# A change to a kernel

A Trainium2 kernel in raw Bass. Each change is traced through the code before it is run; then its result is given, and at the end why.

## The inputs

From the reference program:

~~~python
D_MODEL = 1024
BATCH = 1
SEQ = 256
DEPTH = 2
CHUNK = 64
Q_BLOCK = 128
LN_EPS = 1e-5
SB_HEADS = 8
SB_HEAD_DIM = 64
SB_WIDTH = SB_HEADS * SB_HEAD_DIM
RET_HEADS = 4
RET_HEAD_DIM = 128
RET_WIDTH = RET_HEADS * RET_HEAD_DIM
EVEN_IN = 3 * SB_WIDTH + 4 * RET_WIDTH
EVEN_MIX = SB_WIDTH + RET_WIDTH
DIFF_HEADS = 8
DIFF_HEAD_DIM = 64
DIFF_V_DIM = 2 * DIFF_HEAD_DIM
DIFF_QK = DIFF_HEADS * 2 * DIFF_HEAD_DIM
DIFF_VW = DIFF_HEADS * DIFF_V_DIM
ODD_IN = 2 * DIFF_QK + DIFF_VW
N_GROUPS = 4
EXPERTS_PER_GROUP = 8
N_EXPERTS = N_GROUPS * EXPERTS_PER_GROUP
TOP_K = 2
EXPERT_FF = 512
MOE_BLOCK = 128
N_EVEN = (DEPTH + 1) // 2
N_ODD = DEPTH // 2
GRID_W = 64
CTX_LEN = 256
N_MIXERS = 4
EPS = 1e-6
ROPE_THETA = 10000.0
NEG_INF = -1e30
HEAD_DIM = 64
D_FF = -(-(8 * D_MODEL) // (3 * 256)) * 256
SWA_HEADS = D_MODEL // HEAD_DIM
SWA_KV_HEADS = 4
SWA_WINDOW = 128
NA_HEADS = D_MODEL // HEAD_DIM
NA_KH = 8
NA_KW = 16
NA_QCB = 16
NA_SLAB = 2 * NA_KW
MLA_HEADS = 16
MLA_NOPE = 64
def setup_inputs(seed=0):
    out = dict(first_inputs(seed))
    for name, value in second_inputs(seed + 1).items():
        if name != "x":
            out[name + "_2"] = value
    return out
def setup_inputs(seed=0):
    import zlib
    import numpy as np
    out = dict(_drawn_inputs(seed))
    spreads = {}
    factors = {'b_ada': 2.813,
     'ret_gn_g': 8.0,
     'lambda_q1': 3.441,
     'lambda_k1': 5.108,
     'lambda_q2': 3.379,
     'lambda_k2': 4.735,
     'diff_subln_g': 8.0,
     'moe_b_group': 8.0,
     'moe_b_router': 5.877,
     'b_ada_2': 4.385,
     'g_mix_2': 8.0,
     'g_ffn_2': 2.67,
     'swa_g_q_2': 8.0,
     'swa_g_k_2': 8.0,
     'swa_sink_2': 8.0,
     'na_g_q_2': 8.0,
     'na_g_k_2': 8.0,
     'na_rpb_2': 8.0}
    for name, (base, spread) in spreads.items():
        noise = np.random.default_rng([zlib.crc32(name.encode()), seed]).standard_normal(out[name].shape)
        drawn = base * np.exp(spread * noise) if base else spread * noise
        out[name] = __import__('jax').numpy.asarray(drawn.astype(out[name].dtype))
    for name, factor in factors.items():
        out[name] = (out[name] * factor).astype(out[name].dtype)
    return out
~~~

## The kernel

This version passes the check below. Parts that the changes do not touch are left out, as marked.

~~~python
from contextlib import ExitStack
import numpy as np
import concourse.bass as bass
from concourse import mybir
F32 = mybir.dt.float32
I32 = mybir.dt.int32
ALU = mybir.AluOpType
ACT = mybir.ActivationFunctionType
AX_X = mybir.AxisListType.X
P = 128
D = 1024
KT = D // P
S = 256
# ... lines 14 to 20 left out
D_FF = 2816
FFT = D_FF // P
HQ, HKV = 16, 4
# ... lines 24 to 28 left out
RING = 12
SLOT = 2048
# ... lines 31 to 37 left out
PASSES = tuple(len(v) for v in PASS_RANKS)
# ... lines 39 to 54 left out
CONST = {}
# ... lines 56 to 63 left out
CONST_W = _at
X_BANKS, CTX_BANKS, ALL_BANKS = (0, 1, 2, 3, 4), (5, 6, 7), tuple(range(8))
# ... lines 66 to 75 stand in the diff
    steps += [("nrm", 0), ("nrm", 1), ("swap", 0)] + [("nrm", j) for j in range(2, 5)]
    steps += [("head", n) for n in range(HQ + 5)]
    steps += [("out", i) for i in range(8)] + [("sq", 1), ("rms", 1)]
    for c in range(CHUNKS):
        n = range(4 * c, min(4 * c + 4, FFT))
# ... lines 81 to 86 left out
COLS = {}
# ... lines 88 to 95 left out
def shape_constants():
# ... lines 97 to 149 left out
    half = 16
# ... lines 151 to 160 left out
def build(nc, a, out):
    ctx = ExitStack()
    with ctx:
        def sb(name, shape, dt=F32):
            return ctx.enter_context(nc.sbuf_tensor(name, shape, dt))
        def sem(name):
            return ctx.enter_context(nc.semaphore(name))
        ring = sb("ring", [P, RING, SLOT])
# ... lines 169 to 174 left out
        mod = sb("mod", [P, 4, 48, 2])
# ... lines 176 to 185 left out
        bank = [ctx.enter_context(nc.psum_tensor(f"bank{i}", [P, 512], F32)) for i in range(8)]
        def K(name):
            lo, hi = CONST[name]
            return const[:, lo:hi]
        def C(name, i=0, n=None):
            lo, hi = COLS[name]
# ... lines 192 to 194 left out
        after = first[:, 1920:2048]
# ... lines 196 to 200 left out
        def W(lo, *dims):
            n = int(np.prod(dims))
            v = work[:, lo:lo + n]
            if len(dims) == 1:
                return v
            names = "abcd"[:len(dims)]
            return v.rearrange(f"p ({' '.join(names)}) -> p {' '.join(names)}", **dict(zip(names, dims)))
        def X(lo, *dims):
            n = int(np.prod(dims))
            v = scratch[:, lo:lo + n]
            if len(dims) == 1:
                return v
            names = "abcd"[:len(dims)]
            return v.rearrange(f"p ({' '.join(names)}) -> p {' '.join(names)}", **dict(zip(names, dims)))
# ... lines 215 to 254 left out
        nq = W(0, 8, S)
# ... lines 256 to 261 stand in the diff
        hc = res[:, 1]
        uc = X(2048, KT, S)
        cq = u[:, 1]
        ck, cks, cv = ckv[:, 0:2], ckv[:, 2:4], ckv[:, 4:6]
        cz = [X(0, 512), X(512, 512), W(11520, 512), cq[:, 0:2].rearrange("p a s -> p (a s)")]
# ... lines 267 to 282 left out
        tile0, slot0 = {}, {}
        loads = []
        state = {"t": 0, "n": 0, "x": ALL_BANKS, "at": 0, "ctx": 0}
        per_pos = [0] * RING
        bank_of, nth, ahead = [], [], []
        last_in, used = [None] * 8, [0] * 8
        def new_tile(b):
            t = state["t"]
            bank_of.append(b)
            ahead.append(last_in[b])
            used[b] += 1
            nth.append(used[b])
            last_in[b] = t
            state["t"] += 1
            return t
        def x_banks(banks):
            state["x"], state["at"] = banks, 0
        def new_load(src, rel):
            r = state["n"] % RING
            per_pos[r] += 1
            loads.append((r, per_pos[r], src, rel))
            state["n"] += 1
        def job(name, tiles, sources=(), release=None):
            tile0[name] = state["t"]
            slot0[name] = len(loads)
            for _ in range(tiles):
                new_tile(state["x"][state["at"] % len(state["x"])])
                state["at"] += 1
            for i, src in enumerate(sources):
                by_tile = release is None or i == len(sources) - 1
                new_load(src, ("tile", state["t"] - 1) if by_tile else ("down", release + i + 1))
        def panel(w, g):
            return [w[g, half].rearrange("p (k n) -> p k n", n=512) for half in range(2)]
        ada_nth = {}
        def ada_jobs(L, g0, g1):
            w = a["w_ada"][L] if L < 2 else a["w_ada_2"][L - 2]
# ... lines 319 to 325 stand in the diff
                dot_nth[L, i] = len(dot_nth) + 1
                dot_at[L, i] = len(loads)
                new_load(w[i if L < 2 else i - 8].rearrange("p (k n) -> p k n", n=D), ("dots", dot_nth[L, i]))
# ... lines 329 to 332 left out
        def context_sources(kind, i):
# ... lines 334 to 341 left out
            if kind in ("gate", "up"):
                return pair("ctx_gate_up", (i + FFT * (kind == "up")) // 2)
# ... lines 344 to 350 stand in the diff
            if kind == "v3":
# ... lines 352 to 362 left out
        def ctx_jobs(*point):
            n = ctx_plan(*point)
            points[point], todo[:n] = todo[:n], []
            for kind, i in points[point]:
                if kind == "head":
                    if i < HQ:
                        ctx_tile("S", i)
# ... lines 370 to 372 left out
                        ctx_tile("T", i - 3)
                elif kind != "sq":
                    ctx_tile(kind, i)
                key, src = context_sources(kind, i)
# ... lines 377 to 381 left out
        def expert_jobs(l):
            moe_banks.append([last_in[b] for b in X_BANKS])
            for i, ranks in enumerate(PASS_RANKS[l]):
                ctx_jobs(l, i, "g")
                for ph in range(6):
                    phase_at[l, i, ph] = len(loads)
                    for rank in ranks:
                        new_load((l, rank, ph), ("phase", 6 * i + ph + 1))
                    ctx_jobs(l, i, ph)
                    if ph == 3:
                        ctx_jobs(l, i, "t")
# ... lines 393 to 402 stand in the diff
        job("adafin0a", 1)
        job("even.0", 4, panel(a["even_w_in"][0], 0))
        dot_jobs(0, 8, 12)
        job("even.1", 4, panel(a["even_w_in"][0], 1))
        dot_jobs(0, 12, 16)
# ... lines 408 to 486 left out
        for L in (2, 3):
# ... lines 488 to 513 left out
                if n >= 5 and n % 2:
                    job(f"aO{L}.{(n - 5) // 2}", 1)
# ... lines 516 to 525 stand in the diff
        NB = {2: 0, 3: 10}
        RMS_N = {2: (5, 6), 3: (7, 8)}
        U_N = {2: (8, 16), 3: (24, 32)}
# ... lines 529 to 531 left out
        def NT(L, i):
            if L == 2:
                return tile2["nrm", i]
            if i < 8:
                return tile0[f"in3.{2 + i // 4}"] + 2 * (i % 4) + 1
            return tile0[f"in3.{4 + (i - 8) // 4}"] + (1, 2, 4, 5)[i % 4]
        def IT(g, i):
# ... lines 539 to 547 stand in the diff
        moved = [sem(f"bank{i}_moved") for i in range(8)]
        loaded = [sem(f"slot{i}_loaded") for i in range(RING)]
        mloaded = [[sem(f"moe{l}_slot{i}_loaded") for i in range(RING)] for l in range(2)]
        down_used = sem("down_slot_used")
# ... lines 552 to 562 left out
        u_act, u_dve = sem("u_by_act"), sem("u_by_dve")
# ... lines 564 to 569 left out
        soft_z, soft_e, soft_p = sem("scores_shifted"), sem("exponentials_ready"), sem("probabilities_ready")
# ... lines 571 to 580 left out
        for l in range(2):
            moe.append({n: sem(f"moe{l}_{n}") for n in (
                "selected", "gathered", "xg_by_act", "xg_by_dve", "phase", "silu", "hidden", "turned", "turned_out",
                "y_by_act", "y_by_dve", "spread_ready", "scattered", "summed", "step")})
        chain_v, chain_a = sem("dve_step"), sem("act_step")
        chain_adac = sem("modulation_sums_turned")
        res_ready = sem("residual_complete")
# ... lines 588 to 593 stand in the diff
            "head_squares", "head_normed", "second_key_squares", "second_key_normed"))
        c_z, c_e, c_p = sem("ctx_maxima"), sem("ctx_exponentials"), sem("ctx_probabilities")
        def is_filled(eng, t):
            eng.wait_ge(filled[bank_of[t]], nth[t])
        def is_moved(eng, t):
            eng.wait_ge(moved[bank_of[t]], nth[t])
        def T(name, i=0):
            return tile0[name] + i
        def B(t):
            return bank[bank_of[t]]
        block = ctx.enter_context(nc.Block())
        @block.sync
        def _(sp):
            def expert_load(l, e, ph, r, landed):
                at = slice(e, e + 1) if isinstance(e, int) else bass.ds(e - 1, 1)
                if ph < 4:
                    w = a["moe_w1"] if ph < 2 else a["moe_w3"]
                    src = w[l, at, ph % 2].rearrange("a p (k n) -> p (a k) n", n=512)
                else:
                    src = a["moe_w2"][l, at, ph - 4].rearrange("a p (k n) -> p (a k) n", n=D)
                dst = ring[:, r, :].rearrange("p (k n) -> p k n", n=src.shape[2])
                sp.dma_start(dst, src).then_inc(landed, 16)
            def expert_id(at):
                return sp.value_load(info[0:1, at], min_val=1, max_val=N_EXPERTS)
            def left_over(l):
                m = moe[l]
                sp.wait_ge(info_done, 2 * l + 2)
                more = sp.value_load(info[0:1, 0:1], min_val=1, max_val=MAX_GROUPS)
                with sp.Fori(0, more) as i:
                    e = [expert_id(bass.ds(1 + RANKED + GRP * i + j, 1)) for j in range(GRP)]
                    for ph in range(6):
                        freed, first = 6 * PASSES[l] + ph - 2, 1
# ... lines 626 to 641 left out
            for n, (r, count, src, _) in enumerate(loads):
# ... lines 643 to 645 left out
                if behind:
                    l = behind[0]
                    sp.wait_ge(moe[l]["phase"], more * 6 + (6 * PASSES[l] - 2 + (n - moe_end[l]) // GRP))
                elif n >= RING:
# ... lines 650 to 654 left out
                    elif kind == "dots":
                        sp.wait_ge(dots_done, v)
                    elif kind == "phase":
                        sp.wait_ge(moe[loads[n - RING][2][0]]["phase"], v)
                    else:
                        sp.wait_ge(down_used, v)
                if isinstance(src, tuple):
                    l, rank, ph = src
                    if n == phase_at[l, 1 if l == 0 else 0, 0]:
                        sp.wait_ge(info_done, 2 * l + 1)
                    if l == 0 and rank < GRP:
                        held[rank] = FIXED[rank]
                    elif ph == 0:
                        held[rank] = expert_id(slice(1 + rank, 2 + rank))
                    expert_load(l, held[rank], ph, r, loaded[r])
# ... lines 670 to 677 stand in the diff
        def _(pe):
            def open_tile(t):
                if ahead[t] is not None:
                    is_moved(pe, ahead[t])
                return B(t)
            def mm(o, l, r, start=True, stop=True):
                return pe.matmul(o, l, r, start=start, stop=stop, skip_group_check=True)
            def slot(n):
                r, count, src, _ = loads[n]
                pe.wait_ge(loaded[r], 16 * count)
                return ring[:, r, :].rearrange("p (k n) -> p k n", n=src.shape[2])
            def panel_slots(name):
                n = slot0[name]
                s0, s1 = slot(n), slot(n + 1)
                return lambda k: (s0, s1)[k // 4][:, k % 4]
            def ada(L, g0, g1):
                pe.wait_ge(condrep_done, 1)
                for g in range(g0, g1):
# ... lines 696 to 701 left out
                    r.then_inc(filled[bank_of[t]], 1)
            def ada_sums(L, part):
# ... lines 704 to 707 left out
                lo = CONST["quad"][0]
# ... lines 709 to 712 left out
            def project(name, rhs, width, tiles=4, first_tile=0, w=None):
                w = w or panel_slots(name)
                for i in range(tiles):
                    t = T(name, first_tile + i)
                    b = open_tile(t)
                    for k in range(KT):
                        r = mm(b[:, 0:width], w(k)[:, P * i:P * i + P], rhs(k), start=k == 0, stop=k == KT - 1)
                    r.then_inc(filled[bank_of[t]], 1)
# ... lines 721 to 758 left out
                def rhs(k):
                    if k not in seen:
                        if k < U_DVE:
                            pe.wait_ge(u_dve, U_DVE * n + k + 1)
                        else:
                            pe.wait_ge(u_act, (KT - U_DVE) * n + k - U_DVE + 1)
                        seen.add(k)
                    return u[:, 0, k]
# ... lines 767 to 818 left out
                            one_tile(ctile["S", i], lambda o: [
                                (o[:, S * b:S * b + S], cq[at, i // 2, P * b:P * b + P], keys) for b in range(2)])
                        if i % 2 and i >= 5:
                            pair = (i - 5) // 2
                            is_moved(pe, ctile["T", 2 * pair])
                            is_moved(pe, ctile["T", 2 * pair + 1])
# ... lines 825 to 831 left out
                            t = ctile["T", v]
# ... lines 833 to 851 left out
                            is_moved(pe, ctile["up", 4 * c + f])
# ... lines 853 to 1069 left out
            def experts(l):
# ... lines 1071 to 1122 left out
                for i, ranks in enumerate(PASS_RANKS[l]):
                    experts = len(ranks)
                    def ranked(ph, j):
                        r, count = loads[phase_at[l, i, ph] + j][0:2]
# ... lines 1127 to 1141 left out
            def u_in(base):
                seen = set()
                def rhs(k):
                    if k not in seen:
                        pe.wait_ge(u_act, base + k + 1)
                        seen.add(k)
                    return u[:, 0, k]
                return rhs
# ... lines 1150 to 1152 left out
            def rotate(i):
                pe.wait_ge(nrm_q, i + 1)
                src = wq[:, i] if i < 8 else kx[:, i - 8]
                one_tile(RT(i), lambda o: [(o[:, 0:S], K("rot"), src)])
            def attention(L):
                for n in range(HQ + 4):
                    if n < HQ:
# ... lines 1160 to 1162 left out
                        for far in range(2):
                            for d in range(2):
                                at = slice(64 * d, 64 * d + 64)
                                kv = n // 2 // 2
                                if L == 2:
                                    q = wq[at, n // 2]
                                    own, kept = (kx, ck) if kv % 2 == d else (kxs, cks)
# ... lines 1170 to 1174 left out
                                if far:
                                    r.then_inc(filled[bank_of[tiles[d]]], 1)
                    if 2 <= n < HQ + 2:
                        v = n - 2
                        for d in range(2):
                            t = T(f"aT{L}.{v}", d)
                            z = zbuf[L][(2 * v + d) % 6]
                            pe.wait_ge(soft_p, SB0[L] + 2 * v + d + 1)
# ... lines 1183 to 1185 left out
                            r.then_inc(filled[bank_of[t]], 1)
# ... lines 1187 to 1201 left out
                                calls.append((o[64 * j:64 * j + 64, 0:S], val, pT[:, v % 4, kb], kb == 0, kb == 3))
                        one_tile(t, lambda o: calls)
# ... lines 1204 to 1227 stand in the diff
                    ctx("rms2a")
                ru = u_in(U_N[L][0])
# ... lines 1230 to 1294 left out
        def _(act):
            def f(o, i, func, **kw):
                return act.activation(o, i, func, **kw)
# ... lines 1298 to 1323 left out
            def copy_tile(t, o, width, func=ACT.Copy, **kw):
                is_filled(act, t)
                f(o, B(t)[:, 0:width], func, **kw).then_inc(moved[bank_of[t]], 1)
# ... lines 1327 to 1335 left out
                                is_moved(act, ctile["down", 4 * (CHUNKS - 1) + k // 2])
# ... lines 1337 to 1371 left out
                            t = ctile["S", i]
                            if i >= 4:
                                is_filled(act, ctile["T", i - 4])
# ... lines 1375 to 1385 left out
                            copy_tile(ctile["T", v], cpT[:, v % 2].rearrange("p a s -> p (a s)"), 512)
                    elif kind == "gate":
                        if i % 4 == 0 and i:
                            is_filled(act, ctile["down", i - 1])
# ... lines 1390 to 1473 left out
            def experts(l):
# ... lines 1475 to 1487 left out
                def one_pass(i, ctx):
# ... lines 1489 to 1495 left out
                    f(sil, bank[2][:, :], ACT.Silu).then_inc(m["silu"], 1)
# ... lines 1497 to 1500 left out
                    f(hidT.rearrange("p a b -> p (a b)"), bank[4][:, :], ACT.Copy).then_inc(m["turned_out"], 1)
# ... lines 1502 to 1504 left out
                    f(ysb[:, 0:512], bank[4][:, :], ACT.Copy).then_inc(m["y_by_act"], 1)
# ... lines 1506 to 1516 left out
            def rms(L, half, name):
                if half == 0 and L == 2:
                    act.wait_ge(x_act, 4 * KT)
                sqv = W(0, KT, S)
                for k in range(KT):
# ... lines 1522 to 1528 stand in the diff
                for k in range(KT):
                    cnt["cent"] += 1
                    act.wait_ge(cent_done, cnt["cent"])
                    f(u[:, 0, k], u[:, 0, k], ACT.Identity, bias=mod[:, L, 24 * half + k, 0:1]).then_inc(u_act, 1)
            def head_norms(L):
                def square(i):
                    if L == 3 and i < 8:
                        src = nq[:, i]
                        is_moved(act, T(f"in3.{i // 4}", i % 4))
                    elif L == 3:
                        src = nk[:, i - 8]
                        is_moved(act, IT(i // 4, i % 4))
                    else:
                        src = wq[:, i] if i < 8 else kx[:, i - 8]
# ... lines 1543 to 1545 left out
                    f(nsq(i), src, ACT.Square).then_inc(nsq_done, 1)
# ... lines 1547 to 1566 left out
            def attention(L):
                def exps(q):
                    h, qb = SEQ[q]
                    tS = T(f"aS{L}.{q // 2}", q % 2)
                    act.wait_ge(soft_z, SB0[L] + q + 1)
                    sm = tiny[:, 16 + 16 * (q % 4):32 + 16 * (q % 4)]
                    z = zbuf[L][q % 6]
                    f(z[:, S:2 * S], B(tS)[:, S:2 * S], ACT.Exp, bias=sm[:, 4:5],
                      accum_out=sm[:, 6:7]).then_inc(moved[bank_of[tS]], 1)
# ... lines 1576 to 1583 left out
                for n in range(HQ + 2):
                    for qb in range(2):
                        if n < HQ:
                            exps(2 * n + qb)
# ... lines 1588 to 1593 stand in the diff
                    ctx("rms2a")
                    head_norms(2)
                    copy_tile(T("kswap"), kxs.rearrange("p a s -> p (a s)"), 512)
                    spread(2)
                else:
                    for i in range(8):
                        copy_tile(T(f"in3.{i // 4}", i % 4), nq[:, i], S)
# ... lines 1601 to 1608 stand in the diff
            f(cond[:, :], cols[:, 0:24], ACT.Silu).then_inc(cond_done, 1)
            spread(0)
            act.wait_ge(loaded[loads[3][0]], 16)
            act.dma_start(const[:, 2 * P:CONST_W], a["const"][:, 2 * P:CONST_W]).then_inc(const_in, 16)
            act.wait_ge(loaded[loads[5][0]], 16)
# ... lines 1614 to 1623 left out
        def _(dve):
# ... lines 1625 to 1629 left out
            tt, ts, stt = dve.tensor_tensor, dve.tensor_scalar, dve.scalar_tensor_tensor
            def ada(L, g0, g1):
                for g in range(g0, g1):
# ... lines 1633 to 1636 left out
                    dve.transpose(adaT[:, :], B(t)[:, :]).then_inc(moved[bank_of[t]], 1)
# ... lines 1638 to 1656 left out
            def spread_ready(n):
                for i in range(2):
                    is_moved(dve, T(f"spread{n}", i))
            def dots(L, s0, s1):
                n = {0: 0, 1: 0 if s0 < 8 else 1, 3: 2}[L]
                for i in range(s0, s1):
                    r, count, _, _ = loads[dot_at[L, i]]
                    dve.wait_ge(loaded[r], 16 * count)
                    for c in range(2):
                        w = ring[:, r, D * c:D * c + D]
                        v = dve.tensor_tensor_reduce(out=w, in0=w, in1=spread_in[n], scale=1.0,
                                                     scalar=C("b_ada", 48 * L + 2 * i + c, 1), op0=ALU.mult, op1=ALU.add,
                                                     accum_out=mod[:, L, 2 * i + c, 0:1])
                    v.then_inc(dots_done, 1)
            def dots_ready(L, part):
                dve.wait_ge(dots_done, dot_nth[L, 7 if part == "a" else 23])
                scales(L, part)
# ... lines 1674 to 1692 left out
            def copy_tile(t, o, width):
                is_filled(dve, t)
                dve.tensor_copy(o, B(t)[:, 0:width]).then_inc(moved[bank_of[t]], 1)
# ... lines 1696 to 1723 left out
                            t = ctile["S", i]
# ... lines 1725 to 1745 left out
                                is_moved(dve, ctile["down", i - 4])
# ... lines 1747 to 2096 left out
            def experts(l):
# ... lines 2098 to 2114 left out
                def one_pass(i, ctx):
# ... lines 2116 to 2133 left out
                    tt(hid, sil, bank[3][:, :], ALU.mult).then_inc(m["hidden"], 1)
# ... lines 2135 to 2152 left out
                for k in range(KT):
                    stt(x[:, k], acc[:, k], mod[:, l, 40 + k, 0:1], x[:, k], ALU.mult, ALU.add).then_inc(res_ready, 1)
# ... lines 2155 to 2157 left out
            def rms(L, half, name):
                if half == 1:
                    for k in range(KT):
                        is_moved(dve, T(f"out{L}.{k // 4}", k % 4))
# ... lines 2162 to 2169 stand in the diff
                        ALU.mult).then_inc(cent_done, 1)
                cnt["cent"] += KT
            def add_second(L, names, gate):
                for k, t in enumerate(names):
                    is_filled(dve, t)
                    stt(x[:, k], B(t)[:, 0:S], mod[:, L, gate + k, 0:1], x[:, k], ALU.mult,
                        ALU.add).then_inc(moved[bank_of[t]], 1)
            def head_norms(L):
                def rotate(i):
# ... lines 2179 to 2182 left out
                    tt(w, B(t)[:, 0:S], rope[:, 256:512], ALU.mult).then_inc(moved[bank_of[t]], 1)
                    step(tt(v, v, rope[:, 0:256], ALU.mult))
                    tt(v, v, w, ALU.add).then_inc(nrm_done, 1)
                if L == 2:
                    dve.wait_ge(rope_in, 16)
                    for kind, i in steps2:
                        if kind == "nrm":
# ... lines 2190 to 2193 left out
                            stt(v, v, g, r, ALU.mult, ALU.mult).then_inc(nrm_q, 1)
# ... lines 2195 to 2209 left out
            def attention(L):
                def scalars(n):
                    return tiny[:, 16 + 32 * (n % 2):48 + 32 * (n % 2)].rearrange("p (d c) -> p d c", d=2)
                def shift(n):
# ... lines 2214 to 2239 left out
                    ts(sm[:, :, 4], sm[:, :, 1], -1.0, None, ALU.mult).then_inc(soft_z, 2)
                def norm(n):
                    sm = scalars(n)
                    dve.wait_ge(soft_e, SB0[L] + 2 * n + 2)
# ... lines 2244 to 2248 left out
                for n in range(HQ + 5):
# ... lines 2250 to 2252 left out
                        norm(n - 1)
# ... lines 2254 to 2279 stand in the diff
            experts(1)
# ... lines 2281 to 2283 left out
        def _(pool):
# ... lines 2285 to 2296 left out
            pool.dma_start(dist, a["first"][:, 1536:1920]).then_inc(dist_in, 16)
# ... lines 2298 to 2304 stand in the diff
                    pool.wait_ge(soft_z, SB0[3] + 4 * ((h - 4) // 2) + 3 + h % 2)
                for b in range(2):
                    src = bass.AP(rpb.tensor, h * 465 + (5 - b) * 31 + 15, [[HQ * 465 - 1, 64], [31, 6], [1, 64]])
                    pool.dma_start(btab[64 * b:64 * b + 64, h % 4], src).then_inc(bias_in[h % 4], 16)
# ... lines 2309 to 2311 left out
def lay_out(inputs):
# ... lines 2313 to 2320 left out
    def slots(v, n):
        lead, (rows_, width) = v.shape[:-2], v.shape[-2:]
        per = SLOT // n
        v = v.reshape(-1, rows_ // (per * P), per, P, width // n, n).transpose(0, 4, 1, 3, 2, 5)
        groups = (width // n,) if width > n else ()
        return np.ascontiguousarray(v).reshape(*lead, *groups, rows_ // (per * P), P, SLOT)
    def twice(v):
        return np.concatenate([v.reshape(-1, 1)] * 2)
    parts = [col(g["c"]), col(g["c_2"]), col(g["c_ctx_2"]), col(g["ln1_g"]), col(g["ln1_b"]), col(g["ln2_g"]),
# ... lines 2330 to 2336 left out
    arrays = {"cols": np.ascontiguousarray(np.concatenate(parts, 1)), "const": const, "first": first, "rope": rope}
    for name, key in (("x", "x"), ("ctx", "ctx_2")):
        arrays[name] = np.ascontiguousarray(g[key][0].T.reshape(KT, P, S).transpose(1, 0, 2))
    for name in _INS:
        arrays[name] = np.ascontiguousarray(g[name])
# ... lines 2342 to 2346 left out
    gu = g["w_gate_up_2"].reshape(2, D, 2, FFT, P)
    order = sorted(((gate_up(n, up), up, n) for n in range(FFT) for up in (0, 1)))
    g["w_gate_up_2"] = np.stack([gu[:, :, up, n] for _, up, n in order], 2).reshape(2, D, 2 * D_FF)
    def rows_of(w):
        n = w.shape[-1] // (2 * P)
        w = np.swapaxes(w, -1, -2).reshape(*w.shape[:-2], n, 2, P, D)
        return np.ascontiguousarray(np.swapaxes(w, -3, -2)).reshape(*w.shape[:-3], P, 2 * D)
    arrays["w_ada_t"] = rows_of(g["w_ada"])
    arrays["w_ada_2_t"] = rows_of(g["w_ada_2"][1, :, 2 * D:6 * D])
# ... lines 2356 to 2361 stand in the diff
    return arrays
def kernel(**inputs):
# ... lines 2364 to 2366 left out
    arrays = {f"in_{k}": v for k, v in lay_out(inputs).items()}
# ... lines 2368 to 2374 left out
~~~

## The check

Each version is built for the chip and then run in the instruction-level simulator with its race detector on. The run must end, and the outputs must be finite and agree with the reference within bounds. A version can fail by a data race, a semaphore race, a deadlock, NaN or inf, wrong values, a read of memory that it has not written, or a refusal by the build. The simulator fills memory that was never written with NaN and refuses most reads of bytes that still belong to an earlier tile.

## Change 1, to the kernel above

~~~diff
--- before.py
+++ after.py
@@ -66,10 +66,10 @@
 CHUNKS = -(-FFT // 4)
 U_DVE = 6
 NORM_PAIRS = (4, 0, 1, 2, 3)
+GU_PANELS = FFT // 2
+W_TILES = ("p1", "p6", "p5", "p3", "p2", "p7", "p4")
 def gate_up(n, up):
-    if n < FFT // 4 * 4:
-        return 2 * (n // 4) + up, n % 4
-    return 2 * (FFT // 4), n % 4 + 2 * up
+    return n // 2, n % 2 + 2 * up
 def context_steps():
     steps = [("sq", 0), ("rms", 0)]
     steps += [("q", i) for i in range(8)] + [("k", 0), ("k", 1), ("v", 0), ("v", 1)]
@@ -256,6 +256,14 @@
         nk = W(2048, 8, S)
         nv = W(4096, 2, D)
         hidden = W(0, FFT, S)
+        wsum = [W(5632 + 3072 * (1 - p), 3, 4, 2 * P) for p in range(2)]
+        dsum = [W(5632 + 1536 * p, 3, 512) for p in range(2)]
+        usum = X(256, 3, 4, P)
+        kept = [X(1792 + 768 * p, 3, 2, P) for p in range(2)]
+        hsum = [X(3328 + 384 * p, 3, P) for p in range(2)]
+        parts = X(0, 2, 4, P)
+        first_product, third_part = W(8704, 512), W(5632 + 3072 - 512, 512)
+        total = X(1024, KT, S)
         pT = X(0, 4, 4, S)
         zbuf = {2: [W(4096 + 512 * i, 512) for i in range(6)], 3: [W(6144 + 512 * i, 512) for i in range(6)]}
         btab = W(9216, 4, 6, GRID_W)
@@ -319,7 +327,7 @@
             for g in range(g0, g1):
                 ada_nth[L, g] = len(ada_nth)
                 job(f"ada{L}.{g}", 1, panel(w, g))
-        dot_at, dot_nth = {}, {}
+        dot_at, dot_nth, down_at = {}, {}, {}
         def dot_jobs(L, s0, s1):
             w = a["w_ada_t"][L] if L < 2 else a["w_ada_2_t"]
             for i in range(s0, s1):
@@ -344,7 +352,7 @@
             if kind == "down":
                 c, j = i // 4, i % 4
                 if 4 * c + 4 > FFT:
-                    return ("ctx_down", c, 0), a["w_down_2"][0, 2 * c].rearrange("p (k n) -> p k n", n=D)
+                    return ("ctx_down", c, 0), a["ctx_down_end"][0].rearrange("p (k n) -> p k n", n=D)
                 return ("ctx_down", c, j // 2), a["ctx_down"][j // 2, c].rearrange("p (k n) -> p k n", n=512)
             if kind == "k3":
                 return pair("ctx_kv3", i // 2)
@@ -393,10 +401,24 @@
                 ctx_jobs(l, i, "s")
             moe_end.append(len(loads))
             assert all(v[3][0] in ("phase", "context") for v in loads[-RING:]) and MAX_GROUPS <= 8
+        def winograd_jobs(name, g, sources):
+            x0, y0, z0 = (0, 1, 2) if g % 2 == 0 else (3, 4, 5)
+            tile0[name] = state["t"]
+            slot0[name] = len(loads)
+            for b in (x0, x0, x0, x0, y0, z0, z0):
+                new_tile(b)
+            for src in sources:
+                new_load(src, ("tile", state["t"] - 1))
         def down_jobs(L):
             v = a["w_down_2"]
-            job(f"down{L}", 8, [v[L - 2, i].rearrange("p (k n) -> p k n", n=D) for i in range(FFT // 2)],
-                release=(L - 2) * (FFT // 2 - 1))
+            tile0[f"down{L}"] = state["t"]
+            for b in (6, 4, 5, 1, 7, 3, 2):
+                new_tile(b)
+            for i in range(FFT // 2):
+                down_at[L, i] = len(loads)
+                new_load(v[L - 2, i].rearrange("p (k n) -> p k n", n=D), ("down", (L - 2) * (FFT // 2) + i + 1))
+                if L == 2 and 1 <= i < 7:
+                    dot_jobs(3, 17 + i, 18 + i)
         job("spread0", 2)
         ada_jobs(0, 0, 2)
         dot_jobs(0, 4, 8)
@@ -516,10 +538,10 @@
             for g in range(2):
                 job(f"out{L}.{g}", 4, panel(w_o, g))
             job(f"rms{L}b", 1)
-            for g in range(11):
-                job(f"gu{L}.{g}", 4, panel(a["w_gate_up_2"][L - 2], g))
-                if L == 2 and g < 8:
-                    dot_jobs(3, 8 + 2 * g, 10 + 2 * g)
+            for g in range(GU_PANELS):
+                winograd_jobs(f"gu{L}.{g}", g, panel(a["w_gate_up_2"][L - 2], g))
+                if L == 2 and g < 10:
+                    dot_jobs(3, 8 + g, 9 + g)
             down_jobs(L)
         SEQ = [(2 * (n // 2) + d, n % 2) for n in range(HQ) for d in range(2)]
         SB0 = {2: DIFF_HEADS, 3: DIFF_HEADS + len(SEQ)}
@@ -539,9 +561,13 @@
             return tile0[f"in3.{g}"] + (i if g < 2 else 2 * i if g < 4 else 3 * i)
         def RT(i):
             return tile2["rot", i]
-        def GU(L, n, up=False):
-            g, i = gate_up(n, up)
-            return tile0[f"gu{L}.{g}"] + i
+        def PT(name, product):
+            return tile0[name] + W_TILES.index(product)
+        W_SUMS = {"s1": 1, "s3": 2, "s2": 3, "s4": 4}
+        T_SUMS = {"t1": 1, "t3": 2, "t2": 3, "t4": 4}
+        SUMS_AT = {2: 0, 3: 8 * GU_PANELS}
+        TOKENS_AT = {2: 0, 3: 4 + 4 * GU_PANELS}
+        HIDDEN_AT = {2: 0, 3: 2 * GU_PANELS}
         def nsq(i, width=S):
             return X(1024 + 512 * (i % 2), width)
         filled = [sem(f"bank{i}_filled") for i in range(8)]
@@ -588,6 +614,8 @@
         nsq_done = sem("head_squares_ready")
         wroute_in = sem("router_weights_loaded")
         out_done = sem("output_stored")
+        wsum_done, tsum_done = sem("weight_sums_ready"), sem("token_sums_ready")
+        gate_done, hidden_done, x_done = sem("gate_ready"), sem("hidden_ready"), sem("residual_by_ffn")
         dist_in, x_in = sem("distances_loaded"), sem("input_loaded")
         c_sq, c_cent, c_u = sem("ctx_squares"), sem("ctx_scaled"), sem("ctx_modulated")
         c_nsq, c_nrm, c_nsq3, c_nrm3 = (sem(f"ctx_{n}") for n in (
@@ -670,8 +698,7 @@
                 else:
                     dst = ring[:, r, :].rearrange("p (k n) -> p k n", n=src.shape[2])
                     sp.dma_start(dst, src).then_inc(loaded[r], 16)
-            for i in range(8):
-                is_moved(sp, T("down3", i))
+            sp.wait_ge(x_done, 2 * KT)
             sp.dma_start(out, x).then_inc(out_done, 16)
             sp.wait_ge(out_done, 16)
         @block.tensor
@@ -1204,24 +1231,85 @@
                 for pair in range(HQ // 2):
                     is_moved(pe, T(f"aO{L}.{pair}"))
             def ffn(L):
-                rhs = u_in(U_N[L][1])
-                for g in range(11):
-                    project(f"gu{L}.{g}", rhs, S)
-                for i in range(8):
-                    open_tile(T(f"down{L}", i))
-                for n in range(FFT):
-                    is_moved(pe, GU(L, n, True))
+                ru = u_in(U_N[L][1])
+                lo, hi = slice(0, P), slice(P, S)
+                def sums_ready(at, n):
+                    pe.wait_ge(wsum_done, SUMS_AT[L] + 4 * at + W_SUMS[n])
+                def tokens_ready(at, n):
+                    pe.wait_ge(tsum_done, TOKENS_AT[L] + 4 * at + T_SUMS[n])
+                def product(g, name, w, rhs):
+                    t = PT(f"gu{L}.{g}", name)
+                    o = open_tile(t)
+                    fresh = name in ("p1", "p2", "p7")
+                    for m in range(2):
+                        for k in range(4):
+                            r = mm(o[:, P * m:P * m + P], w(k)[:, P * m:P * m + P], rhs(k), fresh and k == 0, k == 3)
+                    r.then_inc(filled[bank_of[t]], 1)
+                def half(g, i):
+                    s = slot(slot0[f"gu{L}.{g}"] + i)
+                    return lambda k, c: s[:, k, 2 * P * c:2 * P * c + 2 * P]
+                def early(g):
+                    w = half(g, 0)
+                    product(g, "p1", lambda k: w(k, 0), lambda k: ru(k)[:, lo])
+                def p2(g):
+                    w = half(g, 1)
+                    product(g, "p2", lambda k: w(k, 0), lambda k: ru(4 + k)[:, lo])
+                def p7(g):
+                    sums_ready(g, "s3")
+                    tokens_ready(0, "t3")
+                    w = half(g, 0)
+                    product(g, "p7", lambda k: w(k, 1), lambda k: u[:, 0, k, hi])
+                def p6(g):
+                    sums_ready(g, "s2")
+                    tokens_ready(0, "t2")
+                    product(g, "p6", lambda k: wsum[g % 2][:, 1, k], lambda k: usum[:, 1, k])
+                def p5(g):
+                    product(g, "p5", lambda k: wsum[g % 2][:, 0, k], lambda k: usum[:, 0, k])
+                def p3(g):
+                    sums_ready(g, "s4")
+                    product(g, "p3", lambda k: wsum[g % 2][:, 2, k], lambda k: u[:, 0, 4 + k, hi])
+                def p4(g):
+                    tokens_ready(0, "t4")
+                    w = half(g, 1)
+                    product(g, "p4", lambda k: w(k, 1), lambda k: usum[:, 2, k])
+                for g in range(GU_PANELS + 1):
+                    if g < GU_PANELS:
+                        early(g)
+                    if g:
+                        p5(g - 1)
+                    if g < GU_PANELS:
+                        p2(g)
+                    if g:
+                        p3(g - 1)
+                    if g < GU_PANELS:
+                        p7(g)
+                    if g:
+                        p4(g - 1)
+                    if g < GU_PANELS:
+                        p6(g)
                 for i in range(FFT // 2):
-                    w = slot(slot0[f"down{L}"] + i)
-                    for k in range(2):
-                        f = 2 * i + k
-                        for c in range(8):
-                            t = T(f"down{L}", c)
-                            r = mm(B(t)[:, 0:S], w[:, k, P * c:P * c + P], hidden[:, f], f == 0, f == FFT - 1)
-                            if f == FFT - 1:
-                                r.then_inc(filled[bank_of[t]], 1)
-                            elif k == 1 and c == 7:
-                                r.then_inc(down_used, 1)
+                    w = slot(down_at[L, i])
+                    pe.wait_ge(hidden_done, HIDDEN_AT[L] + 2 * ((i + FFT // 2) // 2 + 1))
+                    h, h2, d, e = hidden[:, i], hidden[:, i + FFT // 2], dsum[i % 2], hsum[i % 2]
+                    for name, lhs, rhs, s_, t_ in (
+                            ("p1", w[:, 0, 0:512], h[:, lo], None, None), ("p2", w[:, 1, 0:512], h2[:, lo], None, None),
+                            ("p6", d[:, 1], e[:, 1], "s2", "t2"), ("p5", d[:, 0], e[:, 0], None, None),
+                            ("p3", d[:, 2], h2[:, hi], "s4", None), ("p7", w[:, 0, 512:1024], h[:, hi], None, None),
+                            ("p4", w[:, 1, 512:1024], e[:, 2], None, "t4")):
+                        t = PT(f"down{L}", name)
+                        o = B(t) if i else open_tile(t)
+                        if s_:
+                            sums_ready(GU_PANELS + i, s_)
+                        if t_:
+                            tokens_ready(1 + i, t_)
+                        for m in range(4):
+                            r = mm(o[:, P * m:P * m + P], lhs[:, P * m:P * m + P], rhs, i == 0, i == FFT // 2 - 1)
+                        if i == FFT // 2 - 1 and name != "p4":
+                            r.then_inc(filled[bank_of[t]], 1)
+                    if i == FFT // 2 - 1:
+                        r.then_inc(filled[bank_of[t]], 1)
+                    else:
+                        r.then_inc(down_used, 1)
             def second(L):
                 rms_sums(f"rms{L}a", RMS_N[L][0])
                 if L == 2:
@@ -1522,7 +1610,7 @@
                     if half == 1:
                         is_moved(act, T(f"out{L}.{k // 4}", k % 4))
                     elif L == 3:
-                        is_moved(act, T("down2", k))
+                        act.wait_ge(x_done, k + 1)
                     f(sqv[:, k], x[:, k], ACT.Square).then_inc(sq_act, 1)
                 deviation(T(name), X(0, S), S, D, "eps_rms")
                 act.wait_ge(mod_done, MOD_N[L, half])
@@ -1588,6 +1676,35 @@
                     for qb in range(2):
                         if n >= 2:
                             turned(2 * (n - 2) + qb)
+            def ffn(L):
+                def pair_of(t):
+                    return B(t)[:, 0:S].rearrange("p (a n) -> p a n", a=2)
+                def keep(g, name, i):
+                    t = PT(f"gu{L}.{g}", name)
+                    is_filled(act, t)
+                    f(kept[g % 2][:, i], pair_of(t), ACT.Copy).then_inc(moved[bank_of[t]], 1)
+                for g in range(GU_PANELS + 1):
+                    if g >= 2:
+                        act.wait_ge(hidden_done, HIDDEN_AT[L] + 2 * (g - 2) + 1)
+                    if g < GU_PANELS:
+                        if g >= 2:
+                            is_moved(act, PT(f"gu{L}.{g - 2}", "p2"))
+                        keep(g, "p1", 0)
+                    if g:
+                        keep(g - 1, "p5", 2)
+                        t = PT(f"gu{L}.{g - 1}", "p3")
+                        is_filled(act, t)
+                        f(hidden[:, 2 * g - 2:2 * g, P:S], pair_of(t), ACT.Silu).then_inc(moved[bank_of[t]], 1)
+                    if g < GU_PANELS:
+                        is_moved(act, PT(f"gu{L}.{g}", "p2"))
+                        v = hidden[:, 2 * g:2 * g + 2, 0:P]
+                        f(v, v, ACT.Silu).then_inc(gate_done, 1)
+                        if g >= 2:
+                            act.wait_ge(hidden_done, HIDDEN_AT[L] + 2 * (g - 2) + 2)
+                        keep(g, "p6", 1)
+                t = PT(f"down{L}", "p1")
+                is_filled(act, t)
+                f(first_product, B(t)[:, :], ACT.Copy).then_inc(moved[bank_of[t]], 1)
             def second(L):
                 rms(L, 0, f"rms{L}a")
                 if L == 2:
@@ -1601,8 +1718,7 @@
                     head_norms(3)
                 attention(L)
                 rms(L, 1, f"rms{L}b")
-                for n in range(FFT):
-                    copy_tile(GU(L, n), hidden[:, n], S, ACT.Silu)
+                ffn(L)
             act.dma_start(cols[:, :], a["cols"]).then_inc(cols_in, 16)
             act.dma_start(const[:, 0:2 * P], a["const"][:, 0:2 * P]).then_inc(ident_in, 16)
             act.wait_ge(cols_in, 16)
@@ -2162,8 +2278,7 @@
                 elif L == 2:
                     dve.wait_ge(x_act, 4 * KT)
                 else:
-                    for k in range(KT):
-                        is_moved(dve, T("down2", k))
+                    dve.wait_ge(x_done, KT)
                 invert(T(name), X(0, S))
                 for k in range(KT):
                     stt(u[:, 0, k], x[:, k], mod[:, L, 24 * half + 8 + k, 0:1], X(0, S), ALU.mult,
@@ -2254,26 +2369,141 @@
                     if n >= 6 and n % 2 == 0:
                         pair = (n - 6) // 2
                         copy_tile(T(f"aO{L}.{pair}"), u[:, 0, pair], S)
+            def slot_loaded(n):
+                r, count, src, _ = loads[n]
+                dve.wait_ge(loaded[r], 16 * count)
+                return ring[:, r, :].rearrange("p (k n) -> p k n", n=src.shape[2])
+            def weight_sums(L, g, names):
+                s0, s1 = (slot_loaded(slot0[f"gu{L}.{g}"] + i) for i in range(2))
+                a11, a12, a21, a22 = s0[:, :, 0:2 * P], s1[:, :, 0:2 * P], s0[:, :, 2 * P:], s1[:, :, 2 * P:]
+                block_sums(L, g, names, a11, a12, a21, a22, wsum[g % 2])
+            def block_sums(L, at, names, a11, a12, a21, a22, to):
+                base = SUMS_AT[L] + 4 * at
+                for n in names:
+                    if n == "s1":
+                        r = tt(to[:, 0], a21, a22, ALU.add)
+                    elif n == "s3":
+                        dve.wait_ge(wsum_done, base + W_SUMS["s1"])
+                        r = tt(a21, a11, a21, ALU.subtract)
+                    elif n == "s2":
+                        dve.wait_ge(wsum_done, base + W_SUMS["s1"])
+                        r = tt(to[:, 1], to[:, 0], a11, ALU.subtract)
+                    else:
+                        dve.wait_ge(wsum_done, base + W_SUMS["s2"])
+                        r = tt(to[:, 2], a12, to[:, 1], ALU.subtract)
+                    r.then_inc(wsum_done, 1)
+            def token_sums(L, at, b11, b12, b21, b22, to, halves=None):
+                base = TOKENS_AT[L] + 4 * at
+                if halves:
+                    halves(0)
+                tt(to[:, 0], b12, b11, ALU.subtract).then_inc(tsum_done, 1)
+                if halves:
+                    halves(1)
+                dve.wait_ge(tsum_done, base + T_SUMS["t1"])
+                tt(b12, b22, b12, ALU.subtract).then_inc(tsum_done, 1)
+                tt(to[:, 1], b22, to[:, 0], ALU.subtract).then_inc(tsum_done, 1)
+                dve.wait_ge(tsum_done, base + T_SUMS["t2"])
+                tt(to[:, 2], b21, to[:, 1], ALU.subtract).then_inc(tsum_done, 1)
+            def ffn(L):
+                lo, hi = slice(0, P), slice(P, S)
+                def pair_of(t):
+                    return B(t)[:, 0:S].rearrange("p (a n) -> p a n", a=2)
+                def u_half(i):
+                    dve.wait_ge(u_act, U_N[L][1] + 4 * i + 4)
+                def down_sums(i):
+                    n = FFT // 2
+                    if i >= 2:
+                        dve.wait_ge(down_used, (n - 1) * (L - 2) + i - 1)
+                    else:
+                        is_filled(dve, PT(f"gu{L}.{GU_PANELS - 2}", "p3"))
+                    w = slot_loaded(down_at[L, i])
+                    block_sums(L, GU_PANELS + i, ("s1", "s3", "s2", "s4"), w[:, 0, 0:512], w[:, 1, 0:512],
+                               w[:, 0, 512:1024], w[:, 1, 512:1024], dsum[i % 2])
+                    dve.wait_ge(hidden_done, HIDDEN_AT[L] + 2 * ((i + n) // 2 + 1))
+                    token_sums(L, 1 + i, hidden[:, i, lo], hidden[:, i, hi], hidden[:, i + n, lo], hidden[:, i + n, hi],
+                               hsum[i % 2])
+                token_sums(L, 0, u[:, 0, 0:4, lo], u[:, 0, 0:4, hi], u[:, 0, 4:8, lo], u[:, 0, 4:8, hi], usum, u_half)
+                for g in range(GU_PANELS + 1):
+                    name, last = f"gu{L}.{g}", f"gu{L}.{g - 1}"
+                    if g + 1 < GU_PANELS:
+                        if g:
+                            is_filled(dve, PT(last, "p5"))
+                        weight_sums(L, g + 1, ("s1", "s3"))
+                    elif g < GU_PANELS:
+                        down_sums(0)
+                    if g:
+                        t = PT(last, "p7")
+                        is_moved(dve, PT(last, "p5"))
+                        is_filled(dve, t)
+                        v = kept[(g - 1) % 2]
+                        tt(v[:, 2], v[:, 2], pair_of(t), ALU.add).then_inc(moved[bank_of[t]], 1)
+                    if g < GU_PANELS:
+                        t = PT(name, "p2")
+                        is_moved(dve, PT(name, "p1"))
+                        is_filled(dve, t)
+                        tt(hidden[:, 2 * g:2 * g + 2, lo], kept[g % 2][:, 0], pair_of(t), ALU.add)\
+                            .then_inc(moved[bank_of[t]], 1)
+                    if g:
+                        is_moved(dve, PT(last, "p7"))
+                        is_moved(dve, PT(last, "p3"))
+                        h = hidden[:, 2 * g - 2:2 * g, hi]
+                        tt(h, h, v[:, 2], ALU.mult).then_inc(hidden_done, 1)
+                    if g + 1 < GU_PANELS:
+                        if g:
+                            is_filled(dve, PT(last, "p3"))
+                        weight_sums(L, g + 1, ("s2", "s4"))
+                    if g:
+                        t = PT(last, "p4")
+                        is_moved(dve, PT(last, "p6"))
+                        is_filled(dve, t)
+                        tt(v[:, 1], v[:, 1], pair_of(t), ALU.add).then_inc(moved[bank_of[t]], 1)
+                        is_moved(dve, t)
+                        dve.wait_ge(gate_done, GU_PANELS * (L - 2) + g)
+                        h = hidden[:, 2 * g - 2:2 * g, lo]
+                        tt(h, h, v[:, 1], ALU.mult).then_inc(hidden_done, 1)
+                    if L == 2 and g < 10:
+                        if g == 0:
+                            spread_ready(2)
+                        dots(3, 8 + g, 9 + g)
+                for i in range(1, FFT // 2):
+                    down_sums(i)
+                    if L == 2 and i < 7:
+                        dots(3, 17 + i, 18 + i)
+                if L == 2:
+                    dots_ready(3, "b")
+                def sum_of(o, one, name):
+                    t = PT(f"down{L}", name)
+                    is_filled(dve, t)
+                    return tt(o, one, B(t)[:, :].rearrange("p (a n) -> p a n", a=4), ALU.add)
+                def add_half(c):
+                    for k in range(4 * c, 4 * c + 4):
+                        stt(x[:, k], total[:, k], mod[:, L, 40 + k, 0:1], x[:, k], ALU.mult, ALU.add).then_inc(x_done, 1)
+                def freed(r, name):
+                    t = PT(f"down{L}", name)
+                    r.then_inc(moved[bank_of[t]], 1)
+                    is_moved(dve, t)
+                one = first_product.rearrange("p (a n) -> p a n", a=4)
+                third = third_part.rearrange("p (a n) -> p a n", a=4)
+                is_moved(dve, PT(f"down{L}", "p1"))
+                freed(sum_of(total[:, 0:4, lo], one, "p2"), "p2")
+                freed(sum_of(parts[:, 0], one, "p6"), "p6")
+                freed(sum_of(parts[:, 1], parts[:, 0], "p5"), "p5")
+                freed(sum_of(total[:, 0:4, hi], parts[:, 1], "p3"), "p3")
+                sum_of(total[:, 4:8, hi], parts[:, 1], "p7")
+                freed(sum_of(third, parts[:, 0], "p7"), "p7")
+                add_half(0)
+                freed(sum_of(total[:, 4:8, lo], third, "p4"), "p4")
+                add_half(1)
             def second(L):
                 rms(L, 0, f"rms{L}a")
                 if L == 2:
                     spread(2, KT)
                 head_norms(L)
                 attention(L)
+                weight_sums(L, 0, ("s1", "s3", "s2", "s4"))
                 add_second(L, [T(f"out{L}.{k // 4}", k % 4) for k in range(8)], 16)
                 rms(L, 1, f"rms{L}b")
-                for n in range(FFT):
-                    t = GU(L, n, True)
-                    is_moved(dve, GU(L, n))
-                    is_filled(dve, t)
-                    tt(hidden[:, n], hidden[:, n], B(t)[:, 0:S], ALU.mult).then_inc(moved[bank_of[t]], 1)
-                    if L == 2 and n % 2 and n < 16:
-                        if n == 1:
-                            spread_ready(2)
-                        dots(3, 8 + n - 1, 8 + n + 1)
-                if L == 2:
-                    dots_ready(3, "b")
-                add_second(L, [T(f"down{L}", k) for k in range(8)], 40)
+                ffn(L)
             even()
             experts(0)
             odd()
@@ -2298,7 +2528,8 @@
             route_weights(1)
             pool.wait_ge(res_ready, 2 * KT)
             pool.dma_start(rope, a["rope"]).then_inc(rope_in, 16)
-            pool.wait_ge(soft_z, SB0[3])
+            is_filled(pool, PT(f"gu2.{GU_PANELS - 1}", "p3"))
+            is_filled(pool, PT(f"gu2.{GU_PANELS - 1}", "p6"))
             rpb = a["na_rpb"]
             for h in range(HQ):
                 if h >= 4:
@@ -2356,6 +2587,8 @@
     g["w_ada"] = g["w_ada"][:, :, 0:2 * D]
     for name in PANELS:
         arrays[name] = slots(g[name], 512)
+    arrays["ctx_down_end"] = slots(g["w_down_2"][0, 512 * (FFT // 4):], D)
+    g["w_down_2"] = np.swapaxes(g["w_down_2"].reshape(2, 2, FFT // 2, P, D), 1, 2).reshape(2, D_FF, D)
     for name in ("moe_w2", "w_down_2"):
         arrays[name] = slots(g[name], D)
     arrays["na_rpb"] = np.ascontiguousarray(np.broadcast_to(g["na_rpb_2"].reshape(1, -1), (GRID_W, HQ * 465)))
~~~

### Trace

1. The diff in order.
 - `gate_up`: a panel now holds two gate blocks and two up blocks. `GU_PANELS` = 11.
 - New views in work and scratch: `wsum`, `dsum`, `usum`, `kept`, `hsum`, `parts`, `total`, and others.
 - `down_at` is added. The last context down slot comes from `ctx_down_end`.
 - `winograd_jobs` places seven tiles in banks 0,1,2 or 3,4,5. `down_jobs` places seven tiles in banks 6,4,5,1,7,3,2 and gives every load a "down" release. Dot loads move.
 - `PT` and count bases are added, with semaphores `wsum_done`, `tsum_done`, `gate_done`, `hidden_done`, `x_done`.
 - SP's final store waits on `x_done`.
 - PE, ACT and DVE each get a new `ffn`. `rms` and the L=3 waits use `x_done`.
 - Pool's bias loads wait on two gu2 tiles.
 - `lay_out` swaps `w_down_2` blocks.

2. Is the algebra right? For a gate/up panel, a11 and a12 are the gate columns of the two K halves, and a21 and a22 the up columns. The sums are s1=a21+a22, s2=s1-a11, s3=a11-a21, s4=a12-s2, and t1=b12-b11, t3=b22-b12, t2=b22-t1, t4=b21-t2. One x bank collects p1, p1+p6, +p5, +p3, which ends as C12. The z bank collects p7, then p7+p4. DVE forms p1+p2, (p1+p6+p5)+p7 and (p1+p6)+(p7+p4). These are C11, C22 and C21. The in-place s3 (over a21) and t3 (over b12) are what p7 reads. The algebra closes.

3. Do the layouts agree? `w_down_2.reshape(2, 2, 11, P, D)` with axes 1 and 2 swapped puts blocks i and i+11 into slot i. PE uses `hidden[:, i]` and `hidden[:, i + FFT // 2]`, so this matches. `ctx_down_end` is 256 rows by 1024, so `slots` gives (1, 128, 2048), taken before the swap, and `[0]` is legal.

4. Do the new counts agree?
 - `wsum_done`: the order s1, s3, s2, s4 matches 1, 2, 3, 4. One layer has 4·(11+11)=88, and `SUMS_AT[3]` is 88.
 - `tsum_done`: 4·12=48, and `TOKENS_AT[3]` is 4+44=48.
 - `hidden_done`: 2 per panel, 22 per layer, and `HIDDEN_AT[3]` is 22.
 - `gate_done`: 11 per layer, and the wait is `GU_PANELS * (L - 2) + g`.
 - `x_done`: 8 per layer, and the final wait is 16.
 All five close.

5. `down_used` is next. PE writes, after the seven products of step i:
 `if i == FFT // 2 - 1: r.then_inc(filled[bank_of[t]], 1)`, `else: r.then_inc(down_used, 1)`.
 For L=2, i=0 makes it 1, i=5 makes it 6, i=9 makes it 10, and i=10 adds nothing. So a layer gives 10. DVE's wait uses the same figure: `(n - 1) * (L - 2) + i - 1` with n=11, so the base for L=3 is 10.

6. What do the loads ask for? `new_load(..., ("down", (L - 2) * (FFT // 2) + i + 1))` gives, for L=2, i=0: 1; i=5: 6; i=9: 10; i=10: 11. The old job gave the last source `("tile", state["t"] - 1)` and only the earlier ones a "down" count, with base `(L - 2) * (FFT // 2 - 1)`, that is 10. The new release keeps neither exception. Is the value 11 ever waited for, and can it be met?

7. SP issues loads in list order. For `n >= RING` it applies the release of `loads[n - RING]`, and the last branch is `sp.wait_ge(down_used, v)`. RING is 12, so the twelfth load after L=2's down load i=10 waits for `down_used` >= 11. Does such a load exist? The dot loads of `down_jobs(2)` all precede it (i=1..6). L=3 then adds its `in3` panels, two output panels at two loads each, and 22 gate/up loads from `winograd_jobs`. Even with the `in3` list left out, 26 loads follow, so the twelfth is queued before L=3's first down load. The wait is real.

8. Who can supply the eleventh increment? The printed increment next in PE's order is L=3, i=0. It stands after L=3's gate/up products, whose slots come from SP. If the blocked load is an `in3` or output panel, PE waits in `slot` for it earlier. If it is a gate/up panel, `half(g, i)` waits for it. In either case L=3's down product cannot run, so `down_used` stays at 10 while SP waits for 11. SP also issues everything behind that load, so no other load relieves it.

9. Could an unseen line add one? The old releases for L=2 start at 1 and mean "step 0 done", so an earlier increment would have freed slots too soon. Context loads carry the kind "context", which the printed assertion names. No printed line adds the missing count, and the changed loop itself reaches 10.

10. Does anything stop the run before that? L=2's down waits reach only 10 for i=9, and DVE's largest wait is i=10, asking for 9. Loads i=0..9 free their positions normally, and no L=2 operand depends on the value 11. SP's other waits sit outside this chain.

11. PSUM also deserves a look. `product` starts m=0 and then m=1 in one bank with `fresh and k == 0`, and down starts m=0..3 in one bank with `i == 0`. The Trainium skill's PSUM page states that a `first_mm` matmul clears the written bits of the whole 2 KiB bank on its quadrants, leaving the data. After m=1 starts, the bits for columns 0:128 are clear. The later p6 with start false then overwrites p1 there instead of adding. At down i=1, columns 0:384 lose the i=0 term. That would be finite but wrong. Copies of p1 itself are unharmed, because only bits are cleared. This concerns results that a finished run would show.

12. Remaining places. `tt` on PSUM takes one PSUM input per instruction (`kept`, `first_product`, `parts` or `third_part` being in SBUF), so the operand rule holds. All new elementwise work on PSUM is on ACT and DVE, none on Pool. In the tail, `parts[:, 1]` follows `parts[:, 0]` through `freed`, whose wait orders the read.

13. Weighing. Two faults stand. The written-bits fault would show only in a comparison of outputs. The release value 11 against a count of 10 is met on every schedule in the middle of layer 3's loads, before any output is stored: SP waits for an increment that PE can make only after SP goes on. The forecast is a hang, with wrong values hidden behind it.

Verdict before the run: it deadlocks (chance of passing: 3 in 100).

### Result

The version deadlocked.

~~~text
DeadlockException: Deadlock detected!
simulate(): machine quiescent with 18 timeline(s) still parked — deadlock:
  core 0 I-10058: parked on SemWait { wait: SyncWait { sync_type: semaphore, id: 123, ant_name: Some("slot7_loaded"), wait_mode: sem_ge_imm, wait_value: Some(736), wait_reg: None }, receive_overhead_ns: 12 }
  core 0 I-13425: parked on SemWait { wait: SyncWait { sync_type: semaphore, id: 104, ant_name: Some("bank4_filled"), wait_mode: sem_ge_imm, wait_value: Some(50), wait_reg: None }, receive_overhead_ns: 8 }
  core 0 I-17127: parked on SemWait { wait: SyncWait { sync_type: semaphore, id: 103, ant_name: Some("bank3_filled"), wait_mode: sem_ge_imm, wait_value: Some(65), wait_reg: None }, receive_overhead_ns: 7 }
[cut]
~~~

## Trying a fix

Steps 6 to 8 found this: SP's release of 11 against PE's ten increments. PE's `slot7_loaded` 736 is 16 times 46. ACT's `bank4_filled` 50 and DVE's `bank3_filled` 65 differ by 15, layer 2's 21 minus 6. SP's line is cut. Step 11's written-bits fault is mended too.

~~~diff
--- before.py
+++ after.py
@@ -417,5 +417,6 @@
             for i in range(FFT // 2):
                 down_at[L, i] = len(loads)
-                new_load(v[L - 2, i].rearrange("p (k n) -> p k n", n=D), ("down", (L - 2) * (FFT // 2) + i + 1))
+                rel = ("tile", state["t"] - 1) if i == FFT // 2 - 1 else ("down", (L - 2) * (FFT // 2 - 1) + i + 1)
+                new_load(v[L - 2, i].rearrange("p (k n) -> p k n", n=D), rel)
                 if L == 2 and 1 <= i < 7:
                     dot_jobs(3, 17 + i, 18 + i)
@@ -1244,5 +1245,6 @@
                     for m in range(2):
                         for k in range(4):
-                            r = mm(o[:, P * m:P * m + P], w(k)[:, P * m:P * m + P], rhs(k), fresh and k == 0, k == 3)
+                            r = mm(o[:, P * m:P * m + P], w(k)[:, P * m:P * m + P], rhs(k),
+                                   fresh and m == 0 and k == 0, k == 3)
                     r.then_inc(filled[bank_of[t]], 1)
                 def half(g, i):
@@ -1304,5 +1306,6 @@
                             tokens_ready(1 + i, t_)
                         for m in range(4):
-                            r = mm(o[:, P * m:P * m + P], lhs[:, P * m:P * m + P], rhs, i == 0, i == FFT // 2 - 1)
+                            r = mm(o[:, P * m:P * m + P], lhs[:, P * m:P * m + P], rhs,
+                                   i == 0 and m == 0, i == FFT // 2 - 1)
                         if i == FFT // 2 - 1 and name != "p4":
                             r.then_inc(filled[bank_of[t]], 1)
~~~

The last down load is now released by p4's tile, whose fill follows every read of that slot, and layer 3's counts start at 10, as DVE's do. Each bank gets one start, so later column blocks find clear bits and overwrite once, then accumulate. No semaphore total changes. The risk is a further value fault or race in the long new code, which the hang hid; the algebra and the printed counts close, so a pass is likely. Chance of passing: 77 in 100.

The patched version passed the check.

The run confirms the two mends together; neither was run alone, so the start flags are not proven, and the patched version was not run on a chip. The patch cures the release fault, gives up no printed overlap and adds no order beyond the slot's reads. An eleventh `down_used` increment at the last step would be another place, but DVE's base of 10 per layer would then have to become 11. Naming the parked engines, and reading the difference of 15 as layer 2's share, guess at left-out lines.

## Why change 1 failed

The rule for the hang is that of semaphore counting, as the code uses it: a wait must not exceed what the increments that can come before it give. Before the change the last source of `down_jobs` was released by its tile, and the "down" values had base 10 per layer, so none went past PE's count.

The second fault has the rule that step 11 took from the Trainium skill's PSUM page: a start clears the written bits of the whole bank on its quadrants. Hence no start may come in a bank while another column block there, on the same quadrants, holds a sum that is still to be added to. One start, on the first matmul there, meets this: later blocks find clear bits and overwrite once. The old projection and `down2` loops gave each tile its own bank and one start, so no start cleared another block's bits.

A chip would hang too, since the same semaphore wait is in the program.

The trace in hindsight. The forecast was right, by the real cause. Steps 5 to 8 decided it: ten increments, a release value of 11, and the twelfth later load. Step 9 rested partly on left-out lines; the deadlock and the pass of the patched version fit its conclusion that nothing adds an eleventh increment.

Step 11's second fault holds by the skill's PSUM page on the written bits: a second start in a bank clears the bits of earlier columns, 0:128 in a gate/up product and 0:384 in `down`. The run of the change ended before showing it. The patched version mends it and its outputs agree with the reference, but no run had the release mended and the old start flags, so the wrong values themselves were not seen.

To carry over. When a change rewrites the release values that gate reuse of ring slots, count the increments the consumer loop really makes, last iteration included, and compare them with the largest value a later load waits for.
